# A change to a kernel

A Trainium2 kernel in raw Bass. Each change is traced through the code before it is run; then its result is given, and at the end why.

## The inputs

From the reference program:

~~~python
D_MODEL = 1024
BATCH = 1
SEQ = 256
DEPTH = 1
CHUNK = 64
Q_BLOCK = 128
N_MEM = 256
EPS = 1e-6
HG_HEADS = 4
HG_DK = 128
HG_DV = 128
HG_WIDTH = HG_HEADS * HG_DK
FOX_HEADS = 8
FOX_DH = 64
FOX_WIDTH = FOX_HEADS * FOX_DH
MEM_HEADS = 4
MEM_DH = 128
MEM_WIDTH = MEM_HEADS * MEM_DH
N_BRANCH = 3
D_FF = 2816
CONV_W = 3
IN_SPLITS = (HG_WIDTH, HG_WIDTH, HG_WIDTH, HG_WIDTH,
             FOX_WIDTH, FOX_WIDTH, FOX_WIDTH, FOX_HEADS,
             MEM_WIDTH, N_BRANCH * D_MODEL)
IN_COLS = 4 * HG_WIDTH + 3 * FOX_WIDTH + FOX_HEADS + MEM_WIDTH + N_BRANCH * D_MODEL
HEAD_DIM = 64
N_DIFF_HEADS = (D_MODEL // 2) // (2 * HEAD_DIM)
N_DIL_HEADS = (D_MODEL // 2) // HEAD_DIM
DIFF_WIDTH = N_DIFF_HEADS * 2 * HEAD_DIM
DIL_WIDTH = N_DIL_HEADS * HEAD_DIM
MIX_WIDTH = DIFF_WIDTH + DIL_WIDTH
D_FF_2 = 256 * ((8 * D_MODEL // 3 + 255) // 256)
DILATED_CONFIGS = ((128, 1), (512, 4), (2048, 16))
NUM_BUCKETS = 32
MAX_DISTANCE = 2048
_drawn_inputs = setup_inputs
def setup_inputs(seed=0):
    out = dict(first_inputs(seed))
    for name, value in second_inputs(seed + 1).items():
        if name != "x":
            out[name + "_2"] = value
    return out
def setup_inputs(seed=0):
    import zlib
    import numpy as np
    out = dict(_drawn_inputs(seed))
    spreads = {}
    factors = {'norm_mix_g': 3.459,
     'norm_mem_g': 8.0,
     'hgrn_lb_logits': 8.0,
     'hgrn_norm_g': 6.749,
     'fox_f_bias': 3.678,
     'fox_q_norm_g': 8.0,
     'fox_k_norm_g': 8.0,
     'mem_q_norm_g': 8.0,
     'mem_k_norm_g': 8.0,
     'norm_ffn_g': 11.135,
     'ffn_conv_b': 15.35,
     'ffn1_norm_2': 10.194,
     'lambda_q1_2': 200.0,
     'lambda_k2_2': 200.0,
     'ffn2_norm_2': 30.248,
     'mix_norm_2': 8.0,
     'lambda_k1_2': 64.0,
     'lambda_q2_2': 3.655,
     'subln_gain_2': 64.0,
     'rel_bias_2': 24.784}
    for name, (base, spread) in spreads.items():
        noise = np.random.default_rng([zlib.crc32(name.encode()), seed]).standard_normal(out[name].shape)
        drawn = base * np.exp(spread * noise) if base else spread * noise
        out[name] = __import__('jax').numpy.asarray(drawn.astype(out[name].dtype))
    for name, factor in factors.items():
        out[name] = (out[name] * factor).astype(out[name].dtype)
    return out
~~~

## The kernel

This version passes the check below. Parts that the changes do not touch are left out, as marked.

~~~python
import concourse.bass as bass
from concourse import mybir
from concourse.alu_op_type import AluOpType as ALU
from contextlib import ExitStack
F32 = mybir.dt.float32
F32R = mybir.dt.float32r
U8 = mybir.dt.uint8
I32 = mybir.dt.int32
ACT = mybir.ActivationFunctionType
AXX = mybir.AxisListType.X
EPS = 1e-6
ROOT = 1024 ** -0.5
BIG = 1e30
FF = 2816
HALVES = (1, 2, 4, 8, 16, 32, 64)
LEVELS = [[(b, 32, a, 32 - a) for b in range(0, 128, 32)] for a in HALVES[:5]] + [
    [(b, 32, 32, 32) for b in (0, 64)], [(0, 64, 64, 64)]]
C_ID, C_TRI, C_CM, C_FS = 0, 128, 256, 512
# ... lines 19 to 21 left out
EIGHT = tuple(range(8))
# ... lines 23 to 30 left out
        self.banks, self.n = banks, 0
    def take(self):
        self.n += 1
        return self.banks[(self.n - 1) % len(self.banks)]
class Tiles:
    def __init__(self):
        self.at, self.full, self.free = {}, [0] * 8, [0] * 8
    def take(self, key, b, full=True):
        before = self.free[b]
        self.full[b] += full
        self.free[b] += 1
        self.at[key] = (b, self.full[b], self.free[b])
        return before
class Count:
    def __init__(self, sem):
        self.sem, self.n = sem, 0
    def next(self):
        self.n += 1
        return self.sem, 1
    def now(self):
        return self.sem, self.n
def ffn_plan(f, wa, a0, wv, v0, wd):
    seq = []
    for j in range(12):
# ... lines 55 to 57 left out
        seq += [(("down", f, d), block(wd, 256 * d, 256, 0, 1024)) for d in downs]
    return seq
def cols(w, a, n=256):
    return w[0][:, a:a + n]
def block(w, r, nr, a, n):
# ... lines 63 to 75 stand in the diff
    plan += [(("mq", u), cols(w_in, 3592 + 256 * u)) for u in range(2)]
    branches = [[(("br", bi, u), block(I[name], 0, 512, 512 * u, 512)) for u in range(2)]
# ... lines 78 to 84 stand in the diff
    plan += ffn_plan(1, I["ffn1_w_gate_2"], 0, I["ffn1_w_up_2"], 0, I["ffn1_w_down_2"])
    for name, u, a in (("qa", 0, 0), ("ka", 0, 512), ("va", 0, 1024), ("qa", 1, 0), ("ka", 1, 512), ("va", 1, 1024),
                       ("qb", 0, 1536), ("kb", 0, 2048), ("qb", 1, 1536), ("kb", 1, 2048), ("vb", 0, 2560), ("vb", 1, 2560)):
        plan += [((name, u), cols(w_in2, a + 256 * u))]
    plan += wide_units(4, I["w_out_2"])
    plan += ffn_plan(2, I["ffn2_w_gate_2"], 0, I["ffn2_w_up_2"], 0, I["ffn2_w_down_2"])
    return plan
def v3(x):
    return x.rearrange("p (t n) -> p t n", t=2)
def heads(x, n):
    return x.rearrange("p (h d) -> p h d", h=n)
def build(nc, plan, I, out):
    ctx = ExitStack()
    with ctx:
        def sb(name, n, dt=F32, parts=128):
            return ctx.enter_context(nc.sbuf_tensor(name, [parts, n], dt))
        def sem(name):
            return ctx.enter_context(nc.semaphore(name))
# ... lines 103 to 111 left out
        BIGT = sb("BIGT", 6144)
        HG = sb("HG", 5 * 1024)
        Am, Ax = sb("Am", 1024), sb("Ax", 512)
        Iv, Sg, Vt, Vm = sb("Iv", 1024), sb("Sg", 1024), sb("Vt", 1024), sb("Vm", 1024)
        P = [sb(f"P{i}", 512) for i in range(2)]
# ... lines 117 to 120 left out
        F2 = sb("F2", 256)
        GT, masks, VT = sb("GT", 112), sb("masks", 6 * 32, U8), sb("VT", NROWS)
        ps = ctx.enter_context(nc.psum_tensor("ps", [128, 4096], F32))
        bank = [ps[:, 512 * i:512 * i + 512] for i in range(8)]
# ... lines 125 to 129 left out
        raw_in = [sem(f"raw_in{i}") for i in range(NR)]
        first_in = [sem(f"first_in{p}") for p in range(5)]
        w1_in = [sem(f"w1_in{p}") for p in range(2)]
        x_in, c_in, gt_in, vt_in, fb_in, lam_in, masks_in, mem_in, mt_in, gain_in, bias_in, out_st = (
            sem(n) for n in ("x_in", "c_in", "gt_in", "vt_in", "fb_in", "lam_in", "masks_in", "mem_in", "mt_in", "gain_in",
                             "bias_in", "out_st"))
        xt_hi, xt_lo, mt_hi, mt_lo = (sem(n) for n in ("xt_hi", "xt_lo", "mt_hi", "mt_lo"))
        w0_hi, w0_lo, w1_hi, w1_lo = (sem(n) for n in ("w0_hi", "w0_lo", "w1_hi", "w1_lo"))
# ... lines 138 to 143 stand in the diff
        f_sig, q_sig, q_made, g_sig, g_made = (sem(n) for n in ("f_sig", "q_sig", "q_made", "g_sig", "g_made"))
        am_clear, near_placed = sem("am_clear"), sem("near_placed")
        lb_sub, lb_exp, steps_set = sem("lb_sub"), sem("lb_exp"), sem("steps_set")
        lam_mul, lam_sum, lam_exp, lam_made = (sem(n) for n in ("lam_mul", "lam_sum", "lam_exp", "lam_made"))
        f_made, k_made, f_ln = (sem(n) for n in ("f_made", "k_made", "f_ln"))
        dec_sub, dec_exp, dec_mul = (sem(n) for n in ("dec_sub", "dec_exp", "dec_mul"))
        ch_sub, ch_exp, ch_mul = (sem(n) for n in ("ch_sub", "ch_exp", "ch_mul"))
        ho_sq, ho_sum, ho_rs, ya_made = (sem(n) for n in ("ho_sq", "ho_sum", "ho_rs", "ya_made"))
        lg_neg, lg_abs, lg_exp, lg_one, lg_ln, lf_made = (
            sem(n) for n in ("lg_neg", "lg_abs", "lg_exp", "lg_one", "lg_ln", "lf_made"))
        fk_made, fq_made = (sem(n) for n in ("fk_made", "fq_made"))
        lf_clear = sem("lf_clear")
        mem_sq, mem_rs, gate_sig = (sem(n) for n in ("mem_sq", "mem_rs", "gate_sig"))
        h_sq, h_sum, h_made = (sem(n) for n in ("h_sq", "h_sum", "h_made"))
        guard, pv_done, comb_made, share_made = sem("guard"), sem("pv_done"), sem("comb_made"), sem("share_made")
        bias_neg, bias_made = sem("bias_neg"), sem("bias_made")
        oa_sq, oa_sum, oa_done, sub_made = (sem(n) for n in ("oa_sq", "oa_sum", "oa_done", "sub_made"))
        mrg_fox, mrg_all, m_hi, m_lo = (sem(n) for n in ("mrg_fox", "mrg_all", "m_hi", "m_lo"))
# ... lines 162 to 165 left out
        ident = C[:, C_ID:C_ID + 128]
# ... lines 167 to 171 left out
        Q, K, G, E0, E1 = (HG[:, 1024 * j:1024 * j + 1024] for j in range(5))
# ... lines 173 to 177 left out
        first = BIGT[:, 0:4096].rearrange("p (k s n) -> p k s n", s=2, n=256)
# ... lines 179 to 204 left out
            return BIGT[:, n * 256:n * 256 + 256]
        U = {key: i for i, (key, _) in enumerate(plan)}
        NU = len(plan)
# ... lines 208 to 214 stand in the diff
        def free(key):
            return ps_free[at[key][0]], at[key][2]
        def emptied(key):
            return ps_free[at[key][0]], 1
# ... lines 219 to 222 left out
        def hT_at(k):
# ... lines 224 to 241 left out
        def yT_at(k):
# ... lines 243 to 255 left out
        def gain_col(g, k):
            return GT[:, 8 * g + k:8 * g + k + 1]
# ... lines 258 to 267 left out
        def pe_program(pe):
            W, T = Banks(0, 1), Banks(2, 3, 4, 5)
            WF, UP = Banks(0, 1, 6, 7), Banks(0, 6)
            def take(key, b, filled=True):
                before = tiles.take(key, b, filled)
                if before:
                    pe.wait_ge(ps_free[b], before)
                return bank[b]
            def weights(i):
                pe.wait_ge(w_lo, i + 1)
            def three(o, lw, rw, ks, first, last, ready=None):
                (lh, ll), (rh, rl) = lw, rw
                for k in ks:
                    for j, (l, r) in enumerate(((lh, rh), (lh, rl), (ll, rh))):
                        if j == 0 and ready is not None and (k == ks[0] or k % 2 == 0):
                            pe.wait_ge(*ready(k))
# ... lines 284 to 295 stand in the diff
            def weight_left(i, n, o):
                s = i % NS
                return (lambda k: wh[s][:, k * n + o:k * n + o + 128], lambda k: wl[s][:, k * n + o:k * n + o + 128])
# ... lines 299 to 301 left out
            def weight_wide(i, r):
                s = i % NS
                return (lambda k: wh[s][:, (k - 4 * r) * 512:(k - 4 * r) * 512 + 512],
                        lambda k: wl[s][:, (k - 4 * r) * 512:(k - 4 * r) * 512 + 512])
            def left(src, m):
                return (lambda k: src(k)[0][:, m * 128:m * 128 + 128], lambda k: src(k)[1][:, m * 128:m * 128 + 128])
            def right(src):
                return (lambda k: src(k)[0], lambda k: src(k)[1])
            def rows_out(key, banks, mid=None):
# ... lines 311 to 313 left out
                for m in range(2):
                    ins = three(t[:, m * 256:m * 256 + 256], weight_left(i, 256, m * 128), right(hT_at),
                                EIGHT, True, True)
                    if m == 0 and mid:
                        mid()
                ins.then_inc(ps_full[b], 1)
                unit_end[i] = full(key)
# ... lines 321 to 334 stand in the diff
                weights(i)
                for m in range(2):
                    ins = three(t[:, m * 256:m * 256 + 256], left(src, m), weight_right(i, 256), EIGHT, True, True,
                                ready if m == 0 else None)
                    if m == 0 and mid:
# ... lines 340 to 345 stand in the diff
                if split:
                    turn_no[key] = len(turn_no) + 1
                for q in range(4):
                    k, m = 2 * p + q // 2, q % 2
                    ins = pe.transpose(t[:, q * 128:q * 128 + 128], src[:, m * n + k * 128:m * n + k * 128 + 128], ident)
# ... lines 351 to 357 stand in the diff
                pe.wait_ge(diag_made, 2 * k + 2)
                if k == 0:
                    pe.wait_ge(ones_set, 1)
                for m in range(2):
                    ins = pe.matmul(t[:, m * 128:m * 128 + 128], ones[:, :], diag[:, m * 128:m * 128 + 128], start=True,
                                    stop=True)
                ins.then_inc(ps_full[b], 1)
            def norm_pair(key0, key1, k):
                keys = (key0, key1)
                bs = [[WF.take(), WF.take()] for _ in range(2)]
                for half, ks in enumerate(((4, 5, 6, 7), (0, 1, 2, 3))):
                    for j in range(2):
                        i = U[keys[j]]
                        for m in range(2):
                            b = bs[j][m]
                            t = bank[b] if half else take(keys[j] + (m,), b)
# ... lines 374 to 380 stand in the diff
                                norm_turn(k, 0)
                                norm_turn(k, 1)
                        if half:
# ... lines 384 to 408 stand in the diff
            i_ff, b_ff = U["ff"], T.take()
            t_ff = take("ff", b_ff)
            i, bs = U["hf", 0], [WF.take(), WF.take()]
            ts = [take(("hf", 0, m), bs[m]) for m in range(2)]
            weights(i_ff)
            for n, ks in enumerate(PIECES):
# ... lines 415 to 417 left out
                if n == 4:
                    ins.then_inc(ps_full[b_ff], 1)
                pe.wait_ge(*((w0_lo, n + 1) if n < 4 else (w_lo, i + 1)))
                for m in range(2):
                    ins = three(ts[m][:, 0:256], weight_left(i, 256, m * 128), right(hT_at), ks, n == 0, n == 4)
                    if n == 4:
                        ins.then_inc(ps_full[bs[m]], 1)
# ... lines 425 to 427 left out
            for m in range(2):
                for n, ks in enumerate((EIGHT[0:4], EIGHT[4:8])):
                    if m == 0:
                        pe.wait_ge(*((w_lo, i + 1) if n else (w1_lo, 1)))
                    ins = three(t[:, m * 256:m * 256 + 256], weight_left(i, 256, m * 128), right(hT_at), ks, n == 0, n == 1)
            ins.then_inc(ps_full[b], 1)
# ... lines 434 to 449 stand in the diff
                pe.wait_ge(q_made, 2)
                t = take("kq", b)
# ... lines 452 to 455 left out
                ins.then_inc(ps_full[b], 1)
            def level_products(n):
# ... lines 458 to 465 left out
                ins.then_inc(ps_full[b], 1)
# ... lines 467 to 528 left out
            def pair_scores(i):
                bs = [T.take(), T.take()]
                ts = [take(("s", 1, i + j), bs[j]) for j in range(2)]
# ... lines 532 to 587 left out
                            ins.then_inc(pv_done, 1)
            def mem_values(i):
                h = i - 8
# ... lines 591 to 597 stand in the diff
                                    Vm[:, kb * 512 + h * 128:kb * 512 + h * 128 + 128],
                                    turned(0, i)[:, kb * 256:kb * 256 + 256], start=kb == 0, stop=kb == 1)
                ins.then_inc(pv_done, 1)
            def step(a, s=None, t=None, vs=()):
                if s is not None:
                    pair_scores(s) if a else scores(a, s)
                for v in vs:
                    if a == 0 and v >= 8:
                        mem_values(v)
                    elif a == 1 and v < 8:
                        values(a, v)
                    elif v % 2 == 0:
                        pair_values(a, v)
                if t is not None:
                    turns(a, t)
            def head_turn(name, u, src):
                pe.wait_ge(h_made, HEADS.index((name, u)) + 1)
                turn(("ht", name, u), src, u, 512, False)
            def branch(bi, u, half, src, ready=None):
                i, b = U["br", bi, u], W.take()
                t = take(("br", bi, u, half), b)
                if half == 0:
                    weights(i)
                for m in range(2):
                    o = (2 * half + m) * 128
                    ins = three(t[:, m * 256:m * 256 + 256], weight_left(i, 512, o), right(src), EIGHT[:4], True, True,
                                ready if m == 0 else None)
                ins.then_inc(ps_full[b], 1)
                unit_end[i] = full(("br", bi, u, half))
            def hT_c(k):
# ... lines 628 to 640 left out
            def other_fox_heads():
                step(0, None, 2, [0, 1])
                head_turn("fq", 1, E0)
                head_turn("fk", 1, E1)
            toks_out(("mq", 0), W, mid=other_fox_heads)
            step(0, 4, 3)
            toks_out(("mq", 1), W, mid=lambda: step(0, 5, None, [2, 3]))
            step(0, 6, 4)
            branch(0, 0, 0, yT_at, lambda k: free(("rd", k // 2)))
            step(0, 7, 5)
            branch(0, 0, 1, yT_at)
            step(0, None, 6, [4, 5])
            toks_out(("mk", 0), W, ready=lambda k: (mt_lo, k + 2), mid=lambda: step(0, None, 7))
            head_turn("mq", 0, E0)
# ... lines 655 to 663 stand in the diff
            step(0, 10, 9)
            branch(0, 1, 1, yT_at)
            step(0, 11, None, [8])
            branch(1, 0, 0, hT_at, lambda k: free(("fo", k // 2)))
            step(0, None, 10, [9])
            branch(1, 0, 1, hT_at)
            step(0, None, 11, [10])
            branch(1, 1, 0, hT_at)
            step(0, None, None, [11])
            branch(1, 1, 1, hT_at)
            for u in range(2):
                for half in range(2):
                    branch(2, u, half, hT_c, (lambda k: free(("mo", k // 2))) if (u, half) == (0, 0) else None)
            def begin_half(k, c, banks=T):
                bs = [banks.take(), banks.take()]
                return [take(("out", k, c, m), bs[m]) for m in range(2)]
            def stretch(key, t, m, ks):
                ins = three(t[:, :], left(yhT_at, m), weight_wide(U[key], key[3]), ks, ks[0] == 0, ks[-1] == 7)
                if ks[-1] == 7:
                    ins.then_inc(ps_full[at["out", key[1], key[2], m][0]], 1)
                if m == 1 and ks[-1] == 7:
                    unit_end[U[key]] = full(("out", key[1], key[2], 1))
                elif m == 1 and ks[-1] == 3:
                    ins.then_inc(half_done, 1)
                    half_count[0] += 1
                    unit_end[U[key]] = (half_done, half_count[0])
            def second_half(k):
                ts = begin_half(k, 0)
# ... lines 692 to 699 left out
            ts = begin_half(1, 1)
# ... lines 701 to 719 left out
                             j == 10 or (f, j, n) == (2, 9, 1))
            def down_begin(f, j):
                weights(U["down", f, j])
# ... lines 723 to 733 stand in the diff
                            ins = down_part(f, j - 1, n)
                        ins.then_inc(down_done, 1)
                        unit_end[U["down", f, j - 1]] = (down_done, 10 * f + j)
                if k_next is None:
# ... lines 738 to 745 left out
                for n in (2, 3, 0, 1):
                    down_part(f, 10, n).then_inc(ps_full[acc[n]], 1)
# ... lines 748 to 799 left out
            ts = begin_half(4, 1, W)
# ... lines 801 to 815 left out
        def act_program(act):
            seq = Count(a_seq)
            hi_next = [0]
            def hi_to(i):
                while hi_next[0] <= min(i, NU - 1):
# ... lines 821 to 823 left out
                    if j >= NS:
                        act.wait_ge(*unit_end[j - NS])
                    act.wait_ge(*raw_ready(j))
                    act.activation(wh[j % NS][:, 0:n], raw[j % NR][:, 0:n], ACT.Copy).then_inc(w_hi, 1)
            def begin(key, ahead=2):
                hi_to(U[key] + ahead)
            def turn_hi_part(key, hi, p, scale=1.0):
                act.wait_ge(*full(key))
                act.activation(hi[:, p * 512:p * 512 + 512], bank[at[key][0]][:, :], ACT.Copy,
                               scale=scale).then_inc(turn_hi, 1)
            def values_hi(key, done, hi, p):
                act.wait_ge(pv_done, done)
                act.activation(hi[:, p * 512:p * 512 + 512], bank[at[key][0]][:, :], ACT.Copy).then_inc(turn_hi, 1)
            def turn_hi_gained(key, p, g):
                act.wait_ge(*full(key))
# ... lines 839 to 845 stand in the diff
                        act.wait_ge(*ready[m])
                    before = 4 * k + 2 * (1 - half) + m - 2
                    if before >= 0:
                        act.wait_ge(sq_made, before + 1)
                    act.activation(E0[:, m * 512:m * 512 + 512], X[:, m * 1024 + half * 512:m * 1024 + half * 512 + 512],
                                   ACT.Square, scale=ROOT, accum_out=stat[k][0][:, 2 * half + m:2 * half + m + 1]).then_inc(sq_made, 1)
            def toks_scaled(dst, key, rs, n=256):
                act.wait_ge(*full(key))
# ... lines 854 to 859 stand in the diff
            def norm_turns(k, hold):
                act.wait_ge(*x_ready(k, 0))
                act.wait_ge(*x_ready(k, 1))
                squares(k, 0)
                act.wait_ge(*unit_end[hold])
                for p in (0, 1):
                    turn_hi_gained(("n", k, p), p, k)
            rs0, mrs = stat[0][1], mstat[1]
            act.dma_start(GT[:, :], I["gains"]).then_inc(gt_in, 16)
            act.wait_ge(ones_set, 1)
            act.activation(lams, ones[:, 0:2], ACT.Copy).then_inc(*seq.next())
            act.wait_ge(gt_in, 16)
            for n, ks in enumerate(PIECES):
                act.wait_ge(first_in[n], 16)
                gained_hi(ks, 0, x_first, xt_hi)
                if n == 0:
                    act.activation(wh[0][:, 0:64], GT[:, 48:112], ACT.Copy).then_inc(w_hi, 1)
                act.activation(first_wide(wh[1], ks), first[:, ks[0]:ks[-1] + 1, 1, :],
                               ACT.Copy).then_inc(*((w0_hi, 1) if n < 4 else (w_hi, 1)))
            for p in range(2):
                c = slice(p * 1024, p * 1024 + 1024)
                act.wait_ge(w1_in[p], 16)
                act.activation(wh[2][:, c], raw[2][:, c], ACT.Copy).then_inc(*((w_hi, 1) if p else (w1_hi, 1)))
# ... lines 883 to 888 left out
            for u in range(2):
                s = E0[:, u * 512:u * 512 + 512]
                act.wait_ge(*free(("hf", 0, 1) if u == 0 else ("hf", 1)))
                act.activation(s, s, ACT.Sigmoid).then_inc(f_sig, 1)
            for u in range(2):
# ... lines 894 to 914 stand in the diff
            act.wait_ge(lg_one, 1)
            act.activation(ffa, ffa, ACT.Ln).then_inc(lg_ln, 1)
# ... lines 917 to 923 stand in the diff
                act.activation(E[n % 2], E[n % 2], ACT.Exp).then_inc(dec_exp, 1)
            def gate_sigmoid(j):
                g = BIGT[:, j * 1024:j * 1024 + 1024]
                act.wait_ge(*free(("gate", 2 * j + 1)))
                act.activation(g, g, ACT.Sigmoid).then_inc(gate_sig, 1)
            def mem_squares(half):
                act.wait_ge(mem_in, 16)
                for m in range(2):
                    if half or m:
                        act.wait_ge(mem_sq, 2 * half + m)
                    act.activation(Vm[:, 0:512], Hn[:, m * 1024 + half * 512:m * 1024 + half * 512 + 512], ACT.Square,
                                   accum_out=mstat[0][:, 2 * half + m:2 * half + m + 1]).then_inc(mem_sq, 1)
# ... lines 936 to 1018 left out
            act.wait_ge(*unit_end[U["mq", 1]])
# ... lines 1020 to 1024 left out
            begin(("mk", 0))
            act.wait_ge(mem_rs, 1)
            act.wait_ge(*full(("ht", "fk", 1)))
            head_norm("mk", 0, mrs, E1, sq_a)
# ... lines 1029 to 1039 stand in the diff
                values_hi(("fo", p), values_at(0, 4 * p + 3), hTh, p)
            exps(0, 10)
            exps(0, 11)
# ... lines 1043 to 1046 left out
            def merged_hi(p):
                h = (hTh if p > 1 else yTh)[:, p % 2 * 512:p % 2 * 512 + 512]
                act.wait_ge(mrg_all, p + 1)
                act.wait_ge(*unit_end[U["br", 1, 1] if p > 1 else U["br", 0, 1]])
                act.activation(h, merged[:, p * 512:p * 512 + 512], ACT.Copy).then_inc(m_hi, 1)
# ... lines 1052 to 1081 left out
            def ffn(f, k, yT_free, k_next):
                for j in range(11):
                    n = 11 * f + j
                    keys = (("up", f, j, 0), ("up", f, j, 1))
# ... lines 1086 to 1100 left out
                    if f == 0:
                        for m in range(2):
                            act.activation(c[:, m * 256:m * 256 + 256], g[:, m * 256:m * 256 + 256], ACT.Identity,
                                           scale=col("cw", 44 + 2 * j + m), bias=col("cb", 2 * j + m)).then_inc(cv_in, 1)
# ... lines 1105 to 1213 left out
        def dve_program(dve):
            seq = Count(v_seq)
            lo_next = [0]
            def lo_to(i):
                while lo_next[0] <= min(i, NU - 1):
                    j = lo_next[0]
                    lo_next[0] += 1
                    n = width(j)
                    dve.wait_ge(w_hi, j + 1)
                    dve.tensor_tensor(wl[j % NS][:, 0:n], raw[j % NR][:, 0:n], wh[j % NS][:, 0:n].bitcast(F32),
                                      ALU.subtract).then_inc(w_lo, 1)
            def lo_half(j, part):
                c = slice(part * 1024, part * 1024 + 1024)
                if part == 0:
                    dve.wait_ge(w_hi, j + 1)
                else:
                    lo_next[0] = j + 1
                dve.tensor_tensor(wl[j % NS][:, c], raw[j % NR][:, c], wh[j % NS][:, c].bitcast(F32),
                                  ALU.subtract).then_inc(*((w_lo, 1) if part else seq.next()))
            def begin(key, ahead=2):
                lo_to(U[key] + ahead)
            def turn_lo_part(key, hi, lo, p, scale=None):
                h, l, t = hi[:, p * 512:p * 512 + 512], lo[:, p * 512:p * 512 + 512], bank[at[key][0]]
                dve.wait_ge(turn_hi, turn_no[key])
                if scale is None:
                    ins = dve.tensor_tensor(l, t[:, :], h.bitcast(F32), ALU.subtract)
                else:
                    ins = dve.scalar_tensor_tensor(out=l, in0=t[:, :], scalar=scale, in1=h.bitcast(F32),
# ... lines 1242 to 1253 stand in the diff
                dve.wait_ge(*seq.now())
                dve.tensor_scalar(y.bitcast(I32), a.bitcast(I32), -0.5, MAGIC, ALU.mult, ALU.add).then_inc(*seq.next())
                for r in range(3):
                    dve.wait_ge(*seq.now())
                    dve.scalar_tensor_tensor(out=t, in0=y, scalar=-0.5, in1=y, op0=ALU.mult,
                                             op1=ALU.mult).then_inc(*seq.next())
                    dve.wait_ge(*seq.now())
                    dve.tensor_tensor(t, t, a, ALU.mult).then_inc(*seq.next())
                    dve.wait_ge(*seq.now())
                    dve.scalar_tensor_tensor(out=y, in0=t, scalar=1.5, in1=y, op0=ALU.add,
                                             op1=ALU.mult).then_inc(*(seq.next() if r < 2 else (rstd_made, 1)))
            def norm_end(k):
# ... lines 1266 to 1268 left out
                dve.wait_ge(rstd_made, k + 1)
# ... lines 1270 to 1320 left out
            for p in range(2):
                c = slice(p * 1024, p * 1024 + 1024)
                dve.wait_ge(*((w_hi, 3) if p else (w1_hi, 1)))
                dve.tensor_tensor(wl[2][:, c], raw[2][:, c], wh[2][:, c].bitcast(F32),
                                  ALU.subtract).then_inc(*((w_lo, 1) if p else (w1_lo, 1)))
            lo_next[0] = 3
            dve.wait_ge(*full("ff"))
            dve.tensor_copy(F2[0:8, 0:256], bank[at["ff"][0]][0:8, 0:256]).then_inc(*emptied("ff"))
# ... lines 1329 to 1335 left out
            for u in range(2):
                begin(("hq", u))
                s = Q[:, u * 512:u * 512 + 512]
# ... lines 1339 to 1349 stand in the diff
            dve.wait_ge(*seq.now())
            dve.tensor_tensor(lbe[:, 0:4], L0, lbm, ALU.subtract).then_inc(lb_sub, 1)
            dve.tensor_tensor(lbe[:, 4:8], L1, lbm, ALU.subtract).then_inc(lb_sub, 1)
            dve.wait_ge(lb_exp, 1)
            dve.tensor_tensor(lbm, lbe[:, 0:4], lbe[:, 4:8], ALU.add).then_inc(*seq.next())
            dve.wait_ge(*seq.now())
            dve.reciprocal(lbm, lbm).then_inc(*seq.next())
            dve.wait_ge(*seq.now())
            dve.tensor_tensor(lb, lbe[:, 0:4], lbm, ALU.mult).then_inc(*seq.next())
            dve.wait_ge(*seq.now())
# ... lines 1360 to 1362 left out
            dve.wait_ge(*seq.now())
# ... lines 1364 to 1375 left out
            def level_sub(n):
                half = HALVES[n]
# ... lines 1378 to 1391 left out
            def near_out(key, n, a):
                mk = masks[:, n * 32 + a:n * 32 + 32].unsqueeze(1).to_broadcast([128, 8, 32 - a])
# ... lines 1394 to 1417 left out
            def chunk_sub():
                g4, e4 = (x.rearrange("p (h c b) -> p h c b", h=4, b=64) for x in (G, E1))
                last = [g4[:, :, c, 63:64] for c in range(4)]
# ... lines 1421 to 1681 left out
            def ffn(f, k, scale, k_next):
                for j in range(11):
# ... lines 1684 to 1725 left out
                    if f == 0 and 6 <= j < 8:
                        dve.wait_ge(bias_neg, 4)
                        piece = heads(BIGT[:, j * 1024 - 4096:j * 1024 - 3072], 4)
                        dve.tensor_tensor(piece, piece, times.unsqueeze(1).to_broadcast([128, 4, 256]),
                                          ALU.subtract).then_inc(bias_made, 1)
                    o = j % 2 * 512
                    dve.wait_ge(y_hi, n + 1)
                    dve.tensor_tensor(yTl[:, o:o + 512], g[:, :], yTh[:, o:o + 512].bitcast(F32),
# ... lines 1734 to 1748 stand in the diff
            norm_pair(("qa", 0), 3)
            pair_scaled(QA[:, 0:512], ("qa", 0), -0.125)
            pair_scaled(KA[:, 0:512], ("ka", 0))
# ... lines 1752 to 2013 left out
def laid_out(inputs):
    import numpy as np
    I = {name: np.asarray(a) for name, a in inputs.items()}
    c, masks, row, times, log_times = constants()
    weights = weight_plan(I)
    plan = [(key, w.shape[0] // 128 * w.shape[1]) for key, w in weights]
# ... lines 2020 to 2038 left out
    first = np.stack([turned(I["x"][0]).reshape(128, 8, 256), units[1].reshape(128, 8, 256)], 2)
# ... lines 2040 to 2045 left out
def kernel(**inputs):
# ... lines 2047 to 2050 left out
    plan, laid = laid_out(inputs)
# ... lines 2052 to 2059 left out
~~~

## The check

Each version is built for the chip and then run in the instruction-level simulator with its race detector on. The run must end, and the outputs must be finite and agree with the reference within bounds. A version can fail by a data race, a semaphore race, a deadlock, NaN or inf, wrong values, a read of memory that it has not written, or a refusal by the build. The simulator fills memory that was never written with NaN and refuses most reads of bytes that still belong to an earlier tile.

## Change 1, to the kernel above

~~~diff
--- before.py
+++ after.py
@@ -63,13 +63,15 @@
     return w[0][r:r + nr, a:a + n]
 def wide_units(k, w):
     return [(("wo", k, c, r), block(w, 512 * r, 512, 512 * c, 512)) for c in (1, 0) for r in (0, 1)]
+def row_halves(name, w, a):
+    return [((name, r), block(w, 512 * r, 512, a, 512)) for r in range(2)]
 def weight_plan(I):
     w_in, w_in2 = I["w_in"], I["w_in_2"]
     plan = [("ff", cols(w_in, 3584, 8))]
     plan += [(("hf", u), cols(w_in, 512 + 256 * u)) for u in range(2)]
     plan += [(("hq", u), cols(w_in, 256 * u)) for u in range(2)]
-    plan += [(("hg", u), cols(w_in, 1536 + 256 * u)) for u in range(2)]
-    plan += [(("hi", u), cols(w_in, 1024 + 256 * u)) for u in range(2)]
+    plan += row_halves("hg", w_in, 1536)
+    plan += row_halves("hi", w_in, 1024)
     plan += [(("gate", u), cols(w_in, 4104 + 256 * u)) for u in range(12)]
     for u in range(2):
         plan += [((name, u), cols(w_in, a + 256 * u)) for name, a in (("fq", 2048), ("fk", 2560), ("fv", 3072))]
@@ -78,7 +80,7 @@
                 for bi, name in enumerate(("w_br_hgrn", "w_br_fox", "w_br_mem"))]
     plan += branches[0][:1]
     plan += [(("mk", u), cols(I["mem_kv_w"], 256 * u)) for u in range(2)]
-    plan += [(("mv", u), cols(I["mem_kv_w"], 512 + 256 * u)) for u in range(2)]
+    plan += row_halves("mv", I["mem_kv_w"], 512)
     plan += branches[0][1:] + branches[1] + branches[2]
     plan += wide_units(1, I["w_out"])
     plan += ffn_plan(0, I["ffn_w_up"], 0, I["ffn_w_up"], FF, I["ffn_w_down"])
@@ -138,6 +140,7 @@
         ps_full = [sem(f"ps_full{b}") for b in range(8)]
         ps_free = [sem(f"ps_free{b}") for b in range(8)]
         w_hi, w_lo, turn_hi, down_done, half_done = (sem(n) for n in ("w_hi", "w_lo", "turn_hi", "down_done", "half_done"))
+        turn_hi_half, turn_lo_half = sem("turn_hi_half"), sem("turn_lo_half")
         rstd_made, diag_made, ones_set = (sem(n) for n in ("rstd_made", "diag_made", "ones_set"))
         sq_made = sem("sq_made")
         a_seq, v_seq, p_seq = sem("a_seq"), sem("v_seq"), sem("p_seq")
@@ -208,7 +211,7 @@
         tiles = Tiles()
         at = tiles.at
         unit_end = {}
-        turn_no = {}
+        turn_no, first_half = {}, {}
         half_count = [0]
         def full(key):
             return ps_full[at[key][0]], at[key][1]
@@ -284,12 +287,12 @@
                         ins = pe.matmul(o, l(k), r(k), start=first and k == ks[0] and j == 0,
                                         stop=last and k == ks[-1] and j == 2)
                 return ins
-            def crossed(o, lw, ks, first, last, ready=None):
-                lh, ll = lw
+            def wide(o, lh, ks, first, ready=None):
                 for k in ks:
                     if ready is not None and (k == ks[0] or k % 2 == 0):
                         pe.wait_ge(*ready(k))
                     pe.matmul(o, lh(k), hT_both(k), start=first and k == ks[0], stop=False)
+            def narrow(o, ll, ks, last):
                 for k in ks:
                     ins = pe.matmul(o[:, 256:512], ll(k), hT_at(k)[0], start=False, stop=last and k == ks[-1])
                 return ins
@@ -321,14 +324,30 @@
             def take_two(key):
                 b = UP.take()
                 return b, [take(key, b), take(key + ("x",), b + 1, False)]
-            def up_out(key):
-                i = U[key]
-                b, ts = take_two(key)
-                weights(i)
-                for m in range(2):
-                    ins = crossed(ts[m], weight_left(i, 256, m * 128), EIGHT, True, True)
-                ins.then_inc(ps_full[b], 1)
-                unit_end[i] = full(key)
+            def up_each(*keys):
+                for key in keys:
+                    b, ts = take_two(key)
+                    pe.wait_ge(w_hi, U[key] + 1)
+                    for m in range(2):
+                        wide(ts[m], weight_left(U[key], 256, m * 128)[0], EIGHT, True)
+                    weights(U[key])
+                    for m in range(2):
+                        ins = narrow(ts[m], weight_left(U[key], 256, m * 128)[1], EIGHT, True)
+                    ins.then_inc(ps_full[b], 1)
+                    unit_end[U[key]] = full(key)
+            def up_both(*keys):
+                bs, ts = [0, 0], [None, None]
+                for j in range(2):
+                    bs[j], ts[j] = take_two(keys[j])
+                    pe.wait_ge(w_hi, U[keys[j]] + 1)
+                    for m in range(2):
+                        wide(ts[j][m], weight_left(U[keys[j]], 256, m * 128)[0], EIGHT, True)
+                for j in range(2):
+                    weights(U[keys[j]])
+                    for m in range(2):
+                        ins = narrow(ts[j][m], weight_left(U[keys[j]], 256, m * 128)[1], EIGHT, True)
+                    ins.then_inc(ps_full[bs[j]], 1)
+                    unit_end[U[keys[j]]] = full(keys[j])
             def toks_out(key, banks, src=hT_at, ready=None, mid=None):
                 i, b = U[key], banks.take()
                 t = take(key, b)
@@ -340,6 +359,23 @@
                         mid()
                 ins.then_inc(ps_full[b], 1)
                 unit_end[i] = full(key)
+            def toks_halves(name, banks, mids):
+                bs = [banks.take(), banks.take()]
+                for r in range(2):
+                    i = U[name, r]
+                    weights(i)
+                    for m in range(2):
+                        t = bank[bs[m]] if r else take((name, m), bs[m])
+                        ins = three(t[:, :], left(hT_at, m), weight_wide(i, r), EIGHT[4 * r:4 * r + 4], r == 0, r == 1)
+                        if r:
+                            ins.then_inc(ps_full[bs[m]], 1)
+                        elif m == 1:
+                            ins.then_inc(half_done, 1)
+                            half_count[0] += 1
+                            unit_end[i] = (half_done, half_count[0])
+                        if (r, m) in mids:
+                            mids[r, m]()
+                unit_end[i] = full((name, 1))
             def turn(key, src, p, n, split=True):
                 b = T.take()
                 t = take(key, b)
@@ -351,7 +387,10 @@
                 ins.then_inc(ps_full[b], 1)
             def norm_turn(k, p):
                 pe.wait_ge(*x_ready(k, p))
+                first_half[k, p] = len(first_half) + 1
                 turn(("n", k, p), X, p, 1024)
+            def turned_low(k, k2):
+                return free(("n", k, k2 // 2)) if k2 % 2 else (turn_lo_half, first_half[k, k2 // 2])
             def spread(k):
                 b = T.take()
                 t = take(("rb", k), b)
@@ -374,7 +413,7 @@
                             if not half and m == 0:
                                 weights(i)
                             ins = three(t[:, 0:256], weight_left(i, 256, m * 128), right(hT_at), ks, half == 0, half == 1,
-                                        (lambda k2: free(("n", k, k2 // 2))) if j == 0 and m == 0 else None)
+                                        (lambda k2: turned_low(k, k2)) if j == 0 and m == 0 else None)
                             if half:
                                 ins.then_inc(ps_full[b], 1)
                             if not half and j == 0 and m == 1:
@@ -384,25 +423,33 @@
                             unit_end[i] = full(keys[j] + (1,))
                         if half and j == 0:
                             spread(k)
-            def up_pair(key0, key1, k):
-                keys, bs, ts = (key0, key1), [0, 0], [None, None]
-                for half, ks in enumerate(((4, 5, 6, 7), (0, 1, 2, 3))):
-                    for j in range(2):
-                        i = U[keys[j]]
-                        if not half:
-                            bs[j], ts[j] = take_two(keys[j])
-                            weights(i)
-                        for m in range(2):
-                            ins = crossed(ts[j][m], weight_left(i, 256, m * 128), ks, half == 0, half == 1,
-                                          (lambda k2: free(("n", k, k2 // 2))) if j == 0 and m == 0 else None)
-                        if half:
-                            ins.then_inc(ps_full[bs[j]], 1)
-                            unit_end[i] = full(keys[j])
-                        if not half and j == 0:
-                            norm_turn(k, 0)
-                            norm_turn(k, 1)
-                        if half and j == 0:
-                            spread(k)
+            def up_pair(keys, k):
+                bs, ts = [0, 0], [None, None]
+                def highs(j, ks, first):
+                    for m in range(2):
+                        wide(ts[j][m], weight_left(U[keys[j]], 256, m * 128)[0], ks, first,
+                             (lambda k2: turned_low(k, k2)) if j == 0 and m == 0 else None)
+                def lows(j, ks, last):
+                    weights(U[keys[j]])
+                    for m in range(2):
+                        ins = narrow(ts[j][m], weight_left(U[keys[j]], 256, m * 128)[1], ks, last)
+                    if last:
+                        ins.then_inc(ps_full[bs[j]], 1)
+                        unit_end[U[keys[j]]] = full(keys[j])
+                for j in range(2):
+                    bs[j], ts[j] = take_two(keys[j])
+                    pe.wait_ge(w_hi, U[keys[j]] + 1)
+                    highs(j, EIGHT[4:], True)
+                    if j == 0:
+                        norm_turn(k, 0)
+                        norm_turn(k, 1)
+                lows(0, EIGHT[4:], False)
+                lows(1, EIGHT[4:], False)
+                highs(0, EIGHT[:4], False)
+                lows(0, EIGHT[:4], True)
+                spread(k)
+                highs(1, EIGHT[:4], False)
+                lows(1, EIGHT[:4], True)
             pe.wait_ge(ones_set, 1)
             for n in range(9):
                 pe.matmul(bank[5][:, 0:128], ones[:, :], ones[:, :], start=True, stop=True)
@@ -434,16 +481,15 @@
             unit_end[i] = full(("hf", 1))
             rows_out(("hq", 0), WF)
             rows_out(("hq", 1), T, mid=lambda: spread(0))
-            for u in range(2):
-                toks_out(("hg", u), WF)
-            toks_out(("hi", 0), WF)
-            b = T.take()
-            t = take("fft", b)
-            pe.wait_ge(*free("ff"))
-            for m in range(2):
-                ins = pe.transpose(t[:, m * 8:m * 8 + 8], F2[0:8, m * 128:m * 128 + 128], ident[0:8, 0:8])
-            ins.then_inc(ps_full[b], 1)
-            toks_out(("hi", 1), WF)
+            toks_halves("hg", WF, {})
+            def forget_turn():
+                b = T.take()
+                t = take("fft", b)
+                pe.wait_ge(*free("ff"))
+                for m in range(2):
+                    ins = pe.transpose(t[:, m * 8:m * 8 + 8], F2[0:8, m * 128:m * 128 + 128], ident[0:8, 0:8])
+                ins.then_inc(ps_full[b], 1)
+            toks_halves("hi", WF, {(0, 0): forget_turn})
             def own_products():
                 b = T.take()
                 pe.wait_ge(k_made, 1)
@@ -591,7 +637,7 @@
                 if h % 2 == 0:
                     take(("mo", h // 2), 6 + h // 2, False)
                     turn_no["mo", h // 2] = len(turn_no) + 1
-                    pe.wait_ge(*free(("mv", h // 2)))
+                    pe.wait_ge(*free(("mv", 1)))
                 pe.wait_ge(*free(("t", 0, i)))
                 for kb in range(2):
                     ins = pe.matmul(bank[6 + h // 2][:, h % 2 * 256:h % 2 * 256 + 256],
@@ -655,9 +701,8 @@
             head_turn("mq", 1, E0)
             step(0, None, None, [6, 7])
             toks_out(("mk", 1), W)
-            toks_out(("mv", 0), W, mid=lambda: head_turn("mk", 0, E1))
-            step(0, 8)
-            toks_out(("mv", 1), W, mid=lambda: step(0, 9))
+            toks_halves("mv", W, {(0, 0): lambda: head_turn("mk", 0, E1), (0, 1): lambda: step(0, 8),
+                                  (1, 0): lambda: step(0, 9)})
             head_turn("mk", 1, E1)
             step(0, None, 8)
             branch(0, 1, 0, yT_at)
@@ -723,11 +768,13 @@
                 pe.wait_ge(y_lo, 11 * f + j + 1)
             def ffn(f, k, k_next):
                 for j in range(11):
+                    keys = ("up", f, j, 0), ("up", f, j, 1)
                     if j == 0:
-                        up_pair(("up", f, 0, 0), ("up", f, 0, 1), k)
+                        up_pair(keys, k)
+                    elif j == 10 or (j == 9 and k_next is None):
+                        up_each(*keys)
                     else:
-                        up_out(("up", f, j, 0))
-                        up_out(("up", f, j, 1))
+                        up_both(*keys)
                     if 1 <= j < (9 if k_next is None else 10):
                         down_begin(f, j - 1)
                         for n in range(4):
@@ -839,7 +886,7 @@
                 for j in range(2):
                     c = p * 512 + j * 256
                     act.activation(hTh[:, c:c + 256], bank[at[key][0]][:, j * 256:j * 256 + 256], ACT.Copy,
-                                   scale=gain_col(g, 2 * p + j)).then_inc(*((turn_hi, 1) if j else seq.next()))
+                                   scale=gain_col(g, 2 * p + j)).then_inc(turn_hi if j else turn_hi_half, 1)
             def squares(k, half, ready=()):
                 for m in range(2):
                     if ready:
@@ -854,6 +901,10 @@
                 t = bank[at[key][0]]
                 act.activation(dst[:, 0, :], t[:, 0:n], ACT.Copy, scale=rs[:, 0:1]).then_inc(*seq.next())
                 act.activation(dst[:, 1, :], t[:, n:2 * n], ACT.Copy, scale=rs[:, 1:2]).then_inc(*emptied(key))
+            def half_scaled(dst, name, m, rs):
+                act.wait_ge(*full((name, m)))
+                act.activation(dst[:, m * 512:m * 512 + 512], bank[at[name, m][0]][:, :], ACT.Copy,
+                               scale=rs[:, m:m + 1]).then_inc(*emptied((name, m)))
             def gained_hi(ks, g, src, made):
                 for k in ks:
                     act.activation(hTh[:, k * 256:k * 256 + 256], src(k), ACT.Copy, scale=gain_col(g, k)).then_inc(made, 1)
@@ -894,21 +945,18 @@
                 begin(("hq", u))
                 act.wait_ge(*free(("hq", u)))
                 act.activation(E1[:, u * 512:u * 512 + 512], Q[:, u * 512:u * 512 + 512], ACT.Sigmoid).then_inc(q_sig, 1)
-            for u in range(2):
-                begin(("hg", u))
-                s = v3(Sg[:, :])[:, :, u * 256:u * 256 + 256]
-                if u == 0:
-                    act.wait_ge(rstd_made, 1)
-                toks_scaled(s, ("hg", u), rs0)
-                act.wait_ge(*seq.now())
-                act.wait_ge(*free(("hg", u)))
-                act.activation(v3(P[u][:, :]), s, ACT.Sigmoid).then_inc(g_sig, 1)
+            for r in range(2):
+                begin(("hg", r))
+            act.wait_ge(rstd_made, 1)
+            for m in range(2):
+                half_scaled(Sg, "hg", m, rs0)
+                act.wait_ge(*free(("hg", m)))
+                act.activation(P[m][:, :], Sg[:, m * 512:m * 512 + 512], ACT.Sigmoid).then_inc(g_sig, 1)
             act.wait_ge(lb_sub, 2)
             act.activation(lbe, lbe, ACT.Exp).then_inc(lb_exp, 1)
             act.wait_ge(lam_sum, 1)
             act.activation(lams, lams, ACT.Exp).then_inc(lam_exp, 1)
             begin(("hi", 0))
-            toks_scaled(v3(Iv[:, :])[:, :, 0:256], ("hi", 0), rs0)
             toks_scaled(v3(ffx), "fft", rs0, 8)
             act.wait_ge(lg_abs, 1)
             act.activation(ffa, ffa, ACT.Exp, scale=-1.0).then_inc(lg_exp, 1)
@@ -917,7 +965,8 @@
             act.wait_ge(f_made, 1)
             act.activation(E1, E0, ACT.Ln).then_inc(f_ln, 1)
             begin(("hi", 1))
-            toks_scaled(v3(Iv[:, :])[:, :, 256:512], ("hi", 1), rs0)
+            for m in range(2):
+                half_scaled(Iv, "hi", m, rs0)
             begin(("gate", 0))
             def level(n):
                 act.wait_ge(dec_sub, 2 * n + 2)
@@ -1029,11 +1078,11 @@
             begin(("mk", 1))
             head_norm("mk", 1, mrs, E1, sq_a)
             begin(("mv", 0))
-            toks_scaled(v3(Vm[:, :])[:, :, 0:256], ("mv", 0), mrs)
             exps(0, 8)
             begin(("mv", 1))
             exps(0, 9)
-            toks_scaled(v3(Vm[:, :])[:, :, 256:512], ("mv", 1), mrs)
+            for m in range(2):
+                half_scaled(Vm, "mv", m, mrs)
             begin(("br", 0, 1))
             act.wait_ge(*unit_end[U["mv", 1]])
             for p in range(2):
@@ -1242,12 +1291,12 @@
                                                    op0=ALU.mult, op1=ALU.subtract)
                 ins.then_inc(*emptied(key))
             def turn_lo_gained(key, p, g):
-                dve.wait_ge(turn_hi, turn_no[key])
                 for j in range(2):
+                    dve.wait_ge(*((turn_hi, turn_no[key]) if j else (turn_hi_half, first_half[g, p])))
                     c = slice(p * 512 + j * 256, p * 512 + j * 256 + 256)
                     dve.scalar_tensor_tensor(out=hTl[:, c], in0=bank[at[key][0]][:, j * 256:j * 256 + 256],
                                              scalar=gain_col(g, 2 * p + j), in1=hTh[:, c].bitcast(F32), op0=ALU.mult,
-                                             op1=ALU.subtract).then_inc(*(emptied(key) if j else seq.next()))
+                                             op1=ALU.subtract).then_inc(*(emptied(key) if j else (turn_lo_half, 1)))
             def rstd_pair(s0, s1, y):
                 a, t = (x[:, 0:2] for x in scratch_v)
                 dve.scalar_tensor_tensor(out=a, in0=s0, scalar=EPS, in1=s1, op0=ALU.add, op1=ALU.add).then_inc(*seq.next())
@@ -1339,11 +1388,12 @@
                 rows_scaled(s, ("hq", u))
                 dve.wait_ge(q_sig, u + 1)
                 dve.tensor_tensor(s, s, E1[:, u * 512:u * 512 + 512], ALU.mult).then_inc(q_made, 1)
-            for u in range(2):
-                begin(("hg", u))
-                s = v3(Sg[:, :])[:, :, u * 256:u * 256 + 256]
-                dve.wait_ge(g_sig, u + 1)
-                dve.tensor_tensor(s, s, v3(P[u][:, :]), ALU.mult).then_inc(g_made, 1)
+            for r in range(2):
+                begin(("hg", r))
+            for m in range(2):
+                s = Sg[:, m * 512:m * 512 + 512]
+                dve.wait_ge(g_sig, m + 1)
+                dve.tensor_tensor(s, s, P[m][:, :], ALU.mult).then_inc(g_made, 1)
             L0, L1 = VT[:, ROWS["lb"]:ROWS["lb"] + 4], VT[:, ROWS["lb"] + 4:ROWS["lb"] + 8]
             dve.wait_ge(vt_in, 16)
             dve.tensor_tensor(lbm, L0, L1, ALU.max).then_inc(*seq.next())
@@ -1734,15 +1784,18 @@
                                       ALU.subtract).then_inc(y_lo, 1)
                 if k_next is None:
                     return
-                begin(("down", f, 9))
+                following = U["down", f, 10] + 1
+                if f:
+                    lo_to(following)
                 x_part(f, 2, scale)
                 x_part(f, 3, scale)
-                lo_half(U["down", f, 10] + 2, 0)
+                lo_half(following + f, 0)
                 x_part(f, 0, scale)
                 turn_lo_gained(("n", k_next, 2), 2, k_next)
                 turn_lo_gained(("n", k_next, 3), 3, k_next)
                 x_part(f, 1, scale)
-                lo_half(U["down", f, 10] + 2, 1)
+                lo_half(following + f, 1)
+                lo_to(following + 1)
             project(1)
             ffn(0, 1, 1.0, 2)
             ffn(1, 2, 0.5, 3)
~~~

### Trace

1. The diff, hunk by hunk.
 - Plan: `row_halves` makes "hg", "hi" and "mv" units of 512 rows by 512 columns.
 - Semaphores `turn_hi_half`, `turn_lo_half`; dict `first_half`.
 - `crossed` becomes `wide` (512 columns, high weight) and `narrow` (columns 256:512, low weight).
 - `up_out` becomes `up_each` and `up_both` (banks 0/1 and 6/7).
 - `toks_halves`: two banks, K split over two units, `half_done` used.
 - `norm_turn` numbers `first_half`; `turned_low` picks a semaphore; `norm_pair` and `up_pair` use it as `ready`.
 - "hg"/"hi"/"fft" and "mv" issue on PE; `mem_values` waits on ("mv", 1); `ffn` picks the up routine.
 - ScalarE: `turn_hi_gained` increments `turn_hi_half` on its first half; `half_scaled` writes Sg, Iv, Vm.
 - VectorE: `turn_lo_gained` split in halves; Sg products by token half; `lo_to`/`lo_half` reordered at the end of `ffn`.

2. Plan widths. The old unit has 1024/128 × 256 = 2048 columns; the new one has 512/128 × 512 = 2048. `weight_wide(i, r)` reads `(k - 4 * r) * 512`, so r=0 covers k=0..3 and r=1 covers k=4..7, each at 0..2047. Slots and the raw buffer keep their size.

3. `toks_halves` for "hg". WF has handed out 0, 1 for ("hf",0); the take for ("hf",1) is left out. "hg" and "hi" still take four banks in total, so the rotation is kept. At r=0 each m takes its bank with `start` true on k=0; at r=1 the same bank continues with `start` false, and k=7 increments `ps_full`. One increment per filled tile matches `Tiles.take`. The two groups lie in different banks, so neither clears the other's written bits. Output is [128, 512] fp32, one 2 KiB bank, legal. `unit_end` of r=0 is `half_done` at 1, then 2 for "hi", 3 for "mv"; the stretches continue from the same counter. It closes on `half_count[0] += 1`.

4. Layout of Sg. Before, `v3(Sg)[:, m, u*256...]`; now `Sg[:, m * 512:m * 512 + 512]`. Both put token half m at column offset m*512. Scale `rs[:, m:m + 1]` matches m. The sigmoid rereads the copy after `act.wait_ge(*free(("hg", m)))`, which the copy increments itself by `emptied`. VectorE multiplies after `g_sig` m+1. P[m] is a full 512 columns. Closed.

5. Could `begin(("hg", 1))` before any drain block ScalarE? Indices: ff 0, hf 1-2, hq 3-4, hg 5-6, hi 7-8. It converts up to 8, waiting for `unit_end[8-NS]`. NS is left out but is at least 3, as `wl[2]` is filled beside earlier slots. With 3 that is unit 5, `half_done` 1, which PE reaches with weights 5 and freed banks 0 and 1 and without any "hg" drain. No cycle appears.

6. "hi" is drained after `f_ln`. `forget_turn` sits at mids (0, 0), after the first product of r=0, needing only `w_lo` 8, which VectorE issues in `begin(("hg", 1))`. The fft drain can therefore proceed before "hi" is drained. Closed as far as the printed lines go.

7. "mv": both W banks are now taken at r=0, so ("mk",1) must be drained before ("mv",1) is taken. ScalarE runs `head_norm("mk", 1, ...)` before `exps(0, 8)`; the drain line itself is left out. `mem_values` reads both token halves kb, and waits on ("mv", 1), drained second by FIFO ScalarE. Nothing printed fails here.

8. `up_both`: key 0 on banks 0/1, key 1 on 6/7; four open groups in four banks. `wide` starts each bank over 512 columns, `narrow` adds to 256:512 with `start=False`, so it accumulates. The wait `w_hi` covers the high weight and `weights` the low one. Key 1's take needs only the previous pair's drain. Key 1's slot conversion does not need key 0's end with NS at least 3. Closed.

9. The half handshake, producer side. For p=2 of norm k, ScalarE writes hTh columns 1024:1280 (k=4) and increments `turn_hi_half`, then 1280:1536 (k=5) and increments `turn_hi`. VectorE does hTl for k=4 after `turn_hi_half` and increments `turn_lo_half`; then it waits for `turn_hi`, writes hTl for k=5, and increments `emptied(key)`, the `ps_free` that `free(("n", k, 2))` names. So `turn_lo_half` covers only the even k, as c = p*512 + j*256 gives k = 2p + j.

10. Consumer side: which semaphore does each k meet? `turned_low` returns `free(("n", k, k2 // 2)) if k2 % 2 else (turn_lo_half, first_half[k, k2 // 2])`. `wide` calls it under `if ready is not None and (k == ks[0] or k % 2 == 0):`. In `highs(0, EIGHT[4:], True)` ks is 4, 5, 6, 7:
 - k=4: true; waits `turn_lo_half` for p=2.
 - k=5: not ks[0] and odd; no call, no wait.
 - k=6: waits `turn_lo_half` for p=3.
 - k=7: no wait.
The odd branch of `turned_low` is never evaluated. The earlier code waited at k=4 on `free(("n", k, 2))`, which covered 4 and 5 together; the new wait at k=4 covers 4 alone.

11. Does another wait cover k=5? Before `highs(0)` PE runs `take_two(keys[0])`, which waits for banks 0 and 1, and `pe.wait_ge(w_hi, U[keys[j]] + 1)`, a ScalarE conversion count. Neither names VectorE's write of hTl at 1280:1536. `norm_turn(k, 0)` comes after `highs(0)`. `first_half[k, 2]` is reached when VectorE's first half ends; VectorE's second half is issued after it and still runs. PE's `pe.matmul(o, lh(k), hT_both(k), ...)` for k=5 reads the high and low halves meanwhile. The overview in the Trainium skill says that engines synchronise only through semaphores and that unsynced access to one memory is a hazard. Nothing here orders the two accesses.

12. The same hole elsewhere. `highs(0, EIGHT[:4], False)` waits at k=0 and k=2 only; the `weights` waits in between count weight conversions, not the turns for 1 and 3. `norm_pair` passes `lambda k2: turned_low(k, k2)` to `three`, whose condition is `j == 0 and ready is not None and (k == ks[0] or k % 2 == 0)`; again the odd ones are uncovered. So every use of the new handshake has the missing edge.

13. Remaining hunk, the end of `ffn` on VectorE. After f=0, `lo_half(following, ...)` fills the next unit, then `lo_to(following + 1)`. After f=1, `lo_to(following)` precedes `lo_half(following + 1, ...)`. `lo_half` sets `lo_next` at part 1, so counts stay consecutive. Part 1 comes after the turns of p=2 and p=3, but in `up_pair` PE no longer waits for `w_lo` before its first high products, so it does not supply the missing order there.

14. Weighing. Layouts, counts and bank use in the row-halves rework close in the printed lines; the ("mk",1) drain rests on a left-out line. The odd-k reads of hT have lost their ordering, in the first ffn's `up_pair` and again in later norms. The missing edge exists on every schedule, and stale old values would be finite and initialised, so a race report is expected before any value check. The forecast is a data race on hTl, possibly on hTh too, between VectorE or ScalarE writes and PE reads at k=5.

Verdict before the run: it fails with a data race (chance of passing: 4 in 100).

### Result

The version failed with a data race.

~~~text
PsumBankConflict: PSUM bank conflict (core 0): DVE READ(ps) and the earlier Activation READ(ps) both use PSUM bank 2, partitions 0-31, and nothing orders them: the earlier instruction is Activation instruction #183 and engine DVE is only synchronized with Activation instructions through #182.
Prior Instruction I-7136 : ACT Activation out=[dt.float32r@hT_set+1280:[[4096, 128], [1, 256]]] in=[dt.float32@ps_set+1280:[[4096, 128], [1, 256]], 0, dt.float32@GT_set+13:[[112, 128], [1, 1]], 0] func=ActivationFunctionType.Copy  update:S[turn_hi]++1
Current Instruction I-8659 : DVE TensorScalarPtr wait:S[turn_hi_half]>=1 out=[dt.float32r@hT_set+3072:[[4096, 128], [1, 256]]] in=[dt.float32@ps_set+1024:[[4096, 128], [1, 256]], dt.float32@GT_set+12:[[112, 128], [1, 1]], dt.float32@hT_set+1024:[[4096, 128], [1, 256]]] op0=AluOpType.mult reverse0=False op1=AluOpType.subtract reverse1=False apply_transpose=False is_tensor_scalar_addr=False is_scalar_tensor_tensor=True is_tensor_tensor_scan=False negate_second_output=False  update:S[turn_lo_half]++1
~~~

## Trying a fix

The message names a PSUM conflict on bank 2. Activation #183 reads ps at +1280 with gain column 13, norm 1's k=5; VectorE reads ps at +1024 with gain column 12, its k=4. VectorE waits only for `turn_hi_half` at 1 and is ordered through #182. The changed wait in `turn_lo_gained` thus lets the low half j=0 start while `turn_hi_gained` still reads the same bank for j=1; disjoint columns do not help. VectorE must wait for `turn_hi`, which leaves `turn_hi_half` without a use; `turn_lo_half` can stay, as it releases SBUF columns. Steps 10 to 12 found a separate fault: odd k of hT is never waited for. `wide` and `norm_pair` need a wait for every k, while other callers of `three` keep theirs.

~~~diff
--- before.py
+++ after.py
@@ -141,5 +141,5 @@
         ps_free = [sem(f"ps_free{b}") for b in range(8)]
         w_hi, w_lo, turn_hi, down_done, half_done = (sem(n) for n in ("w_hi", "w_lo", "turn_hi", "down_done", "half_done"))
-        turn_hi_half, turn_lo_half = sem("turn_hi_half"), sem("turn_lo_half")
+        turn_lo_half = sem("turn_lo_half")
         rstd_made, diag_made, ones_set = (sem(n) for n in ("rstd_made", "diag_made", "ones_set"))
         sq_made = sem("sq_made")
@@ -279,9 +279,9 @@
             def weights(i):
                 pe.wait_ge(w_lo, i + 1)
-            def three(o, lw, rw, ks, first, last, ready=None):
+            def three(o, lw, rw, ks, first, last, ready=None, every=2):
                 (lh, ll), (rh, rl) = lw, rw
                 for k in ks:
                     for j, (l, r) in enumerate(((lh, rh), (lh, rl), (ll, rh))):
-                        if j == 0 and ready is not None and (k == ks[0] or k % 2 == 0):
+                        if j == 0 and ready is not None and (k == ks[0] or k % every == 0):
                             pe.wait_ge(*ready(k))
                         ins = pe.matmul(o, l(k), r(k), start=first and k == ks[0] and j == 0,
@@ -290,5 +290,5 @@
             def wide(o, lh, ks, first, ready=None):
                 for k in ks:
-                    if ready is not None and (k == ks[0] or k % 2 == 0):
+                    if ready is not None:
                         pe.wait_ge(*ready(k))
                     pe.matmul(o, lh(k), hT_both(k), start=first and k == ks[0], stop=False)
@@ -414,5 +414,5 @@
                                 weights(i)
                             ins = three(t[:, 0:256], weight_left(i, 256, m * 128), right(hT_at), ks, half == 0, half == 1,
-                                        (lambda k2: turned_low(k, k2)) if j == 0 and m == 0 else None)
+                                        (lambda k2: turned_low(k, k2)) if j == 0 and m == 0 else None, 1)
                             if half:
                                 ins.then_inc(ps_full[b], 1)
@@ -887,5 +887,5 @@
                     c = p * 512 + j * 256
                     act.activation(hTh[:, c:c + 256], bank[at[key][0]][:, j * 256:j * 256 + 256], ACT.Copy,
-                                   scale=gain_col(g, 2 * p + j)).then_inc(turn_hi if j else turn_hi_half, 1)
+                                   scale=gain_col(g, 2 * p + j)).then_inc(*((turn_hi, 1) if j else seq.next()))
             def squares(k, half, ready=()):
                 for m in range(2):
@@ -1292,6 +1292,6 @@
                 ins.then_inc(*emptied(key))
             def turn_lo_gained(key, p, g):
+                dve.wait_ge(turn_hi, turn_no[key])
                 for j in range(2):
-                    dve.wait_ge(*((turn_hi, turn_no[key]) if j else (turn_hi_half, first_half[g, p])))
                     c = slice(p * 512 + j * 256, p * 512 + j * 256 + 256)
                     dve.scalar_tensor_tensor(out=hTl[:, c], in0=bank[at[key][0]][:, j * 256:j * 256 + 256],
~~~

VectorE now reads the bank only after both ScalarE reads, as before the change. PE waits for `turn_lo_half` at even k and for the drained bank at odd k, so each hT column is written before its product. The added waits name counts the old code already awaited, so a new deadlock looks unlikely. The main risk is a second fault in the row-halves units or the reordered `lo_half` calls, which rest partly on left-out lines. Chance of passing: 77 in 100.

The patched version passed the check.

The pass confirms that waiting for `turn_hi` clears the bank conflict in the simulator; the patched version was not run on a chip. The patch cures the fault and gives up the overlap of VectorE's first half with ScalarE's second. The odd-k waits were not tested alone. "VectorE must wait for `turn_hi`" is too strong: halves in two different banks could keep the early start.

## Why change 1 failed

The Trainium skill's PSUM page has the rule: two engines on one bank and quadrant must be ordered, reads against reads included. Before the change the wait for `turn_hi` ahead of VectorE's loop covered both reads. On a chip, overlapping reads raise `PSUM_COLLISION` and mostly return wrong data. The second fault's rule: a wait covers only the writes ordered before its increment, so an odd k needs a wait on an increment that follows its own write; the old wait on the drained bank did this once for both k of a pair.

The trace in hindsight. The outcome was reached by a wrong cause: step 14 forecast "a data race on hTl, possibly on hTh too", while the run reported a PSUM bank. Step 9 had the deciding lines, computed the SBUF columns, and never asked which bank both halves share.

Steps 10 to 12 describe a real second fault, which the patched version removes by calling `ready(k)` for every k in `wide` and in `norm_pair`; that it would be reported alone is not run. Step 6 names the wrong call: `w_lo` 8 belongs to unit 7, which VectorE's `begin(("hg", 0))` already reaches (5 + 2), while `begin(("hg", 1))` reaches unit 8 and `w_lo` 9; its conclusion is unharmed, since the count comes earlier than it said. Its "needing only `w_lo` 8" also leaves out the waits in `take` for the banks' earlier tiles and `pe.wait_ge(*free("ff"))` in `forget_turn`; the patched version leaves these lines alone and ran to the end.

On recount unit widths 2048, ScalarE's `begin` reaching unit 8, and `half_done` 1, 2, 3 all hold. Steps 3, 5 and 7 leaned on left-out lines. The pass settles, for the simulator, step 7's drain of ("mk",1), since the patch leaves the "mv" code alone.

To carry over. When a handshake between two engines draining one PSUM tile is split into halves, check whether both halves lie in one bank: ScalarE and VectorE reads of one bank and quadrant must be ordered even at disjoint columns. Then check that every index of the consumer's loop comes after some wait whose count follows the writes of that index.
